# A change to a kernel

A Trainium2 kernel in raw Bass. Each change is traced through the code before it is run; then its result is given, and at the end why.

## The inputs

From the reference program:

~~~python
D_MODEL = 1024
BATCH = 1
SEQ = 512
DEPTH = 2
HEAD_DIM = 64
N_GROUP_HEADS = 4
GROUP_WIDTH = N_GROUP_HEADS * HEAD_DIM
MIX_WIDTH = 4 * GROUP_WIDTH
MLA_Q_RANK = 256
MLA_KV_RANK = 128
MLA_NOPE = 64
MLA_ROPE = 32
MLA_V = 64
SWA_KV_HEADS = 2
SWA_WINDOW = 128
IDX_HEADS = 8
IDX_DIM = 32
DSA_TOPK = 256
FOX_HEADS = 4
D_FF = 4 * D_MODEL
ROPE_THETA = 10000.0
Q_BLOCK = 128
EPS = 1e-6
IN_SPLITS = (
    MLA_Q_RANK, MLA_KV_RANK, MLA_ROPE,
    GROUP_WIDTH, SWA_KV_HEADS * HEAD_DIM, SWA_KV_HEADS * HEAD_DIM,
    GROUP_WIDTH, GROUP_WIDTH, GROUP_WIDTH, IDX_HEADS * IDX_DIM, IDX_DIM, IDX_HEADS,
    GROUP_WIDTH, GROUP_WIDTH, GROUP_WIDTH, FOX_HEADS,
)
IN_WIDTH = sum(IN_SPLITS)
DEPTH_2 = 1
DN_HEADS = 8
DN_DK = 128
DN_DV = 128
DN_QK_WIDTH = DN_HEADS * DN_DK
DN_WIDTH = DN_HEADS * DN_DV
CONV_K = 4
CHUNK = 64
DIL_CONFIGS = ((128, 1), (512, 4), (2048, 16))
HEADS_PER_GROUP = 4
ATTN_HEADS = HEADS_PER_GROUP * len(DIL_CONFIGS)
ATTN_HEAD_DIM = 64
def setup_inputs(seed=0):
    out = dict(first_inputs(seed))
    for name, value in second_inputs(seed + 1).items():
        if name != "x":
            out[name + "_2"] = value
    return out
def setup_inputs(seed=0):
    import zlib
    import numpy as np
    out = dict(_drawn_inputs(seed))
    spreads = {}
    factors = {'mla_q_norm': 8.0,
     'mla_kv_norm': 5.834,
     'swa_sinks': 8.0,
     'fox_b_f': 2.816,
     'norm_w_2': 6.739,
     'ada_b_2': 7.878,
     'a_log_2': 2.984,
     'dn_norm_w_2': 8.0,
     'final_norm_w_2': 2.79}
    for name, (base, spread) in spreads.items():
        noise = np.random.default_rng([zlib.crc32(name.encode()), seed]).standard_normal(out[name].shape)
        drawn = base * np.exp(spread * noise) if base else spread * noise
        out[name] = __import__('jax').numpy.asarray(drawn.astype(out[name].dtype))
    for name, factor in factors.items():
        out[name] = (out[name] * factor).astype(out[name].dtype)
    return out
~~~

## The kernel

This version passes the check below. Parts that the changes do not touch are left out, as marked.

~~~python
import itertools
from contextlib import ExitStack, contextmanager
import numpy as np
import concourse.bass as bass
from concourse import mybir
F32 = mybir.dt.float32
F32R = mybir.dt.float32r
BF16 = mybir.dt.bfloat16
ACT = mybir.ActivationFunctionType
ALU = mybir.AluOpType
AX_X = mybir.AxisListType.X
P = 128
S = 512
D = 1024
T = S // P
KD = D // P
# ... lines 17 to 31 left out
VALUES_W = V_MLA + 256
# ... lines 33 to 40 left out
SPLIT_RING = 3
SLOT = 1056
PAIR_SLOT = 1088
# ... lines 44 to 51 left out
    for _ in range(n):
        pe.matmul(bank[:, 0:P], ident_half[:], ident_half[:], start=True, stop=True)
class WeightRing:
    def __init__(self, nc, ctx):
        self.buf = ctx.enter_context(nc.sbuf_tensor("weight_ring", [P, RING, SLOT], F32))
        self.pairs = ctx.enter_context(nc.sbuf_tensor("weight_pairs", [P, SPLIT_RING, 2, PAIR_SLOT], F32R))
        self.landed = [ctx.enter_context(nc.semaphore(f"weights_landed_{i}")) for i in range(RING)]
        self.rounded = ctx.enter_context(nc.semaphore("weights_rounded"))
        self.split = ctx.enter_context(nc.semaphore("weights_split"))
        self.items_done = ctx.enter_context(nc.semaphore("items_done"))
# ... lines 62 to 72 left out
    def send(self, sp, end):
        self.send_up_to(sp, min(len(self.items), RING + (end - 1 + SPLIT_RING if end else 0)))
# ... lines 75 to 85 left out
    def high(self, act, using):
        while self.n_high < min(len(self.items), using + SPLIT_RING):
            i, n = self.n_high, self.size(self.n_high)
            act.wait_ge(self.landed[i % RING], self.goal[i])
            if i >= SPLIT_RING:
                act.wait_ge(self.items_done, i - SPLIT_RING + 1)
            act.activation(self.pairs[:, i % SPLIT_RING, 0, 0:n], self.buf[:, i % RING, 0:n],
                           ACT.Copy).then_inc(self.rounded, 1)
            self.n_high += 1
    def low(self, dve, using):
        while self.n_low < min(len(self.items), using + SPLIT_RING):
            i, n = self.n_low, self.size(self.n_low)
            dve.wait_ge(self.rounded, i + 1)
            dve.tensor_tensor(self.pairs[:, i % SPLIT_RING, 1, 0:n], self.buf[:, i % RING, 0:n],
                              self.pairs[:, i % SPLIT_RING, 0, 0:n].bitcast(F32), ALU.subtract).then_inc(self.split, 1)
            self.n_low += 1
    def take(self, pe):
        i = self.taken
        self.taken += 1
        pe.wait_ge(self.split, i + 1)
        return [self.pairs[:, i % SPLIT_RING, j, 0:self.size(i)].rearrange("p (k c) -> p k c", k=self.chunks(i))
                for j in (0, 1)]
    def used(self, last_matmul):
        last_matmul.then_inc(self.items_done, 1)
    def sems(self):
        return self.landed + [self.rounded, self.split, self.items_done]
def product(pe, out, lhs, rhs, start, stop):
    pe.matmul(out, lhs[0], rhs[0], start=start, stop=False)
    pe.matmul(out, lhs[0], rhs[1], start=False, stop=False)
    return pe.matmul(out, lhs[1], rhs[0], start=False, stop=stop)
@contextmanager
def stage(nc, names):
    with ExitStack() as ctx:
        sems = [ctx.enter_context(nc.semaphore(n)) for n in names.split()]
        yield sems
        clear(nc, sems)
class Part:
    def __init__(self, nc, ctx):
        self.nc, self.ctx, self.block, self.made = nc, ctx, None, []
    def sems(self, prefix, names):
        made = [self.ctx.enter_context(self.nc.semaphore(f"{prefix}_{n}")) for n in names.split()]
        self.made += made
        return made
# ... lines 129 to 136 left out
def clear(nc, sems):
    nums = sorted(s.num for s in sems)
    starts = [n for n in nums if n - 1 not in nums]
    for start in starts:
        end = start
        while end in nums:
# ... lines 143 to 152 left out
    for side, (high, low) in enumerate(((0, 1), (2, 3))):
# ... lines 154 to 160 left out
def opening(part, nc, sb, psum, weights, x, operand, small, a):
    ident = sb("ident", [P, P])
    ones = sb("ones", [P, P])
    causal = sb("causal", [P, S])
    gate_forms = sb("gate_forms", [P, 8])
    form_rows = nc.inline_tensor(gate_columns(), name="gate_columns")
    ident_half = sb("ident_half", [P, P], BF16)
# ... lines 168 to 178 left out
    with ExitStack() as ctx:
        early = ctx.enter_context(nc.sbuf_tensor("early_root", [P, 1], F32))
        window = ctx.enter_context(nc.sbuf_tensor("window", [P, 2 * P], F32))
# ... lines 182 to 185 left out
        sems, block = part.sems("opening", TAIL_SEMS + " filled cleared masked formed gains_landed vectors_landed others_landed "
                                "vectors_turned stored halved sinks_turned x_landed_0 x_landed_1 x_landed_2 x_landed_3"), part.block
        filled, cleared, masked, formed, gains_landed, vectors_landed, others_landed, vectors_turned, stored, halved = sems[-15:-5]
# ... lines 189 to 288 left out
        def _(pool):
            own = Chain(pool, masked)
            pool.wait_ge(filled, 1)
            own(pool.affine_select(out=ident[:], in_=ident[:], compare_op=ALU.not_equal, fill=1.0, base=0,
                                   pattern=[[-1, P]], channel_multiplier=1))
            pool.wait_ge(filled, 4)
            own(pool.affine_select(out=causal[:], in_=causal[:], compare_op=ALU.is_ge, fill=MASKED, base=S - P,
                                   pattern=[[-1, S]], channel_multiplier=1))
            own(pool.affine_select(out=window[:], in_=window[:], compare_op=ALU.is_ge, fill=MASKED, base=P,
                                   pattern=[[-1, 2 * P]], channel_multiplier=1))
            own(pool.affine_select(out=window[:], in_=window[:], compare_op=ALU.is_gt, fill=MASKED, base=0,
                                   pattern=[[1, 2 * P]], channel_multiplier=-1))
# ... lines 301 to 303 left out
TAIL_SEMS = ("gain_landed tile_done summed gated squared totalled rooted renormed squared_again rooted_again scaled turned "
             "high_rows low_rows tail_own")
class Norm:
    def __init__(self, psum, x, weights, ident, eps, small, work, operand, sems, again=None, ident_half=None):
        self.ident_half = ident_half
        self.SLOTS, self.TURNS = work.shape[1] - 1, 2
        self.psum, self.x, self.weights, self.ident, self.eps = psum, x, weights, ident, eps
        self.rows, self.gain, self.operand = work[:, 0:self.SLOTS, :], work[:, self.SLOTS, :], operand
# ... lines 312 to 385 left out
    def high(self, act, t):
        for b in range(2):
            act.wait_ge(self.turned, 2 * t + b + 1)
            out = self.operand[:, 4 * b:4 * b + 4, 0, t * P:(t + 1) * P]
            if self.again is None:
                act.activation(out, self.bank(t, b), ACT.Copy).then_inc(self.high_rows, 1)
                continue
            for k in range(4):
                copy = act.activation(out[:, k, :], self.bank(t, b)[:, k, :], ACT.Identity,
                                      bias=self.again[1][:, 4 * b + k:4 * b + k + 1])
            copy.then_inc(self.high_rows, 1)
    def low(self, dve, t):
        for b in range(2):
            dve.wait_ge(self.high_rows, 2 * t + b + 1)
            out, high = (self.operand[:, 4 * b:4 * b + 4, j, t * P:(t + 1) * P] for j in (1, 0))
            if self.again is None:
                dve.tensor_tensor(out, self.bank(t, b), high.bitcast(F32), ALU.subtract).then_inc(self.low_rows, 1)
                continue
            for k in range(4):
                rest = dve.scalar_tensor_tensor(out=out[:, k, :], in0=self.bank(t, b)[:, k, :],
                                                scalar=self.again[1][:, 4 * b + k:4 * b + k + 1],
                                                in1=high[:, k, :].bitcast(F32), op0=ALU.add, op1=ALU.subtract)
            rest.then_inc(self.low_rows, 1)
class Residual(Norm):
    def products(self, pe, start, lhs, chunks, per_half, written=None, freed=None, between=None):
        psum, weights = self.psum, self.weights
        if freed is not None:
            pe.wait_ge(*freed[0])
        product_by_tokens(pe, psum, 0, weights, lhs, per_half, chunks, written)
        if freed is not None:
            pe.wait_ge(*freed[1])
        self.second_half(pe, lhs, chunks, per_half, between)
    def second_half(self, pe, lhs, chunks, per_half, between=None):
        psum, weights = self.psum, self.weights
# ... lines 420 to 449 left out
    def add(self, dve, c, t, end, gate=None):
# ... lines 451 to 454 left out
        else:
            dve.wait_ge(self.weights.items_done, end)
        cols = slice(c * 512, (c + 1) * 512)
        prod = self.psum[:, 4 * c + t, :]
        if gate is not None:
# ... lines 460 to 463 left out
            dve.tensor_tensor(buf[:, n % 2, :], prod, row[:, cols], ALU.mult).then_inc(self.gated, 1)
            dve.wait_ge(self.gated, n + 1)
# ... lines 466 to 471 left out
    def finish_dve(self, dve, start, per_half, gate=None, between=None):
        weights, end = self.weights, start + 2 * per_half
# ... lines 474 to 494 left out
    def finish_act(self, act, start, per_half):
        weights, end = self.weights, start + 2 * per_half
# ... lines 497 to 509 left out
        if self.operand is not None:
            weights.high(act, end - SPLIT_RING + 1)
            self.high(act, T - 1)
class Job:
    def __init__(self, scores, width, mask, scale, values, sink=None, sinks=None):
        self.scores, self.width, self.mask, self.scale = scores, width, mask, scale
        self.values, self.sink, self.sinks = values, sink, sinks
# ... lines 517 to 530 stand in the diff
    @block.tensor
    def _(pe):
        def scores(p):
            pair = (2 * p, 2 * p + 1)
            if freed is not None and p < len(freed[1]):
                pe.wait_ge(freed[0], freed[1][p])
            for j in pair:
                if j >= SB:
                    pe.wait_ge(powered, j - SB + 1)
            for i in range(len(jobs[2 * p].scores)):
                for j in pair:
                    lhs, rhs = jobs[j].scores[i]
                    pe.matmul(psum[:, j % SB, 0:jobs[j].width], lhs, rhs, start=(i == 0), stop=False)
            for j in pair:
                first = jobs[j].width - jobs[j].mask.shape[1]
                pe.matmul(psum[:, j % SB, first:jobs[j].width], ident_half[:], jobs[j].mask, start=False,
                          stop=True).then_inc(scored, 1)
        def turn(p):
# ... lines 549 to 568 stand in the diff
                pe.wait_ge(copied_dve, p + 1)
            else:
                pe.wait_ge(copied_act, 2 * p + 2)
            tile = slice(P * (p % T), P * (p % T + 1))
# ... lines 573 to 587 stand in the diff
                for sem, count_needed in values_ready:
                    pe.wait_ge(sem, count_needed)
            if 0 <= p - VALUES < pairs and (p - VALUES) % 2:
                values(p - VALUES - 1)
                values(p - VALUES)
            if p == TURN:
                for sem, count_needed in turns_ready:
                    pe.wait_ge(sem, count_needed)
            if 0 <= p - TURN < pairs:
# ... lines 597 to 602 stand in the diff
        def largest(j):
            dve.wait_ge(scored, j + 1)
            dve.tensor_reduce(stats[:, 4, j:j + 1], psum[:, j % SB, 0:jobs[j].width], AX_X, ALU.max).then_inc(found, 1)
        def shift(j):
            job = jobs[j]
            dve.wait_ge(found, j + 1)
            if job.sink is None:
                dve.tensor_scalar(stats[:, 0, j:j + 1], stats[:, 4, j:j + 1], -job.scale, None,
# ... lines 611 to 614 left out
        def shift_sinks(p):
            js = slice(2 * p, 2 * p + 2)
            dve.wait_ge(shifted, 2 * p + 2)
            dve.tensor_tensor(stats[:, 3, js], stats[:, 0, js], jobs[2 * p].sinks, ALU.subtract).then_inc(sink_shifted, 1)
        def copy(p):
            j = 2 * p + 1
            w = jobs[j].width
# ... lines 622 to 628 stand in the diff
            total = stats[:, 1, js]
            if p in with_sinks:
                dve.wait_ge(sink_powered, with_sinks.index(p) + 1)
                own(dve.tensor_tensor(stats[:, 4, js], total, stats[:, 3, js], ALU.add))
                total = stats[:, 4, js]
            dve.reciprocal(stats[:, 2, js], total).then_inc(inverted, 1)
# ... lines 635 to 641 stand in the diff
            nonlocal n_besides
            for _ in range(times):
                if n_besides < count and n_besides * (needed - 1) < count * (p + 1):
                    if n_besides:
                        dve.wait_ge(besides_done, n_besides)
# ... lines 647 to 650 left out
        for p in range(pairs + STORE + 1):
# ... lines 652 to 662 left out
            if 0 <= p - 1 < pairs:
                invert(p - 1)
            if p == HOLD and held is not None:
                finish_woven(held["dve"])
            if p == HOLD + T and held is not None:
# ... lines 668 to 675 stand in the diff
            js = slice(2 * p, 2 * p + 2)
            act.wait_ge(sink_shifted, with_sinks.index(p) + 1)
            act.activation(stats[:, 3, js], stats[:, 3, js], ACT.Exp).then_inc(sink_powered, 1)
        def power(j):
            job = jobs[j]
# ... lines 681 to 683 left out
            act.activation(probs[:, j % PB, 0:job.width], psum[:, j % SB, 0:job.width], ACT.Exp,
                           bias=stats[:, 0, j:j + 1], scale=job.scale,
                           accum_out=stats[:, 1, j:j + 1]).then_inc(powered, 1)
        def copy(j):
            w = jobs[j].width
# ... lines 689 to 699 stand in the diff
                if not split_copies:
                    copy(2 * (p - TURN) + 1)
            if p < pairs:
                power(2 * p)
                power(2 * p + 1)
                if p in with_sinks:
                    power_sinks(p)
            if p == HOLD and held is not None:
# ... lines 708 to 715 stand in the diff
            for sem, count_needed in ready[T]:
                pool.wait_ge(sem, count_needed)
        for j in range(n):
            pool.wait_ge(inverted, j // 2 + 1)
            rows = probs[:, j % PB, 0:jobs[j].width]
            pool.tensor_scalar(rows, rows, stats[:, 2, j:j + 1], None, ALU.mult).then_inc(normed, 1)
ATTENTION_SEMS = ("scored found shifted powered inverted normed turned copied_act copied_dve valued stored stored_low "
                  "dve_own besides_done sink_shifted sink_powered")
def product_by_tokens(pe, psum, bank, weights, lhs, n_items, chunks, written=None, k=0):
    for i in range(n_items):
        w = weights.take(pe)
        for kk in range(w[0].shape[1]):
# ... lines 728 to 736 left out
def product_by_channels(pe, psum, banks, weights, pair, chunks, written=None, ready=(), between=None):
    k = 0
    for i in range(2):
        w = weights.take(pe)
        n = w[0].shape[1]
        if ready:
            pe.wait_ge(*ready[i])
        for h, bank in enumerate(banks):
# ... lines 745 to 755 left out
def rows(w, k0, kk, c0, c1):
# ... lines 757 to 763 left out
class OutputProducts:
    SLOTS = 3
    HALF = D // 2
    def __init__(self, part, prefix, psum, x, weights, ident, eps, small, gain, scaled, junk, lhs, operand, per_half):
        self.per_half, self.weights, self.lhs, self.psum, self.x = per_half, weights, lhs, psum, x
        self.block, self.ident, self.gain, self.scaled_rows, self.junk = part.block, ident, gain, scaled, junk
# ... lines 770 to 772 left out
        (self.gain_landed, self.tile_done, self.summed, self.scaled, self.squared, self.turned, self.high_rows,
         self.low_rows, self.mean_own) = part.sems(prefix, OUT_SEMS)
# ... lines 775 to 793 left out
    def fill(self, stored_low, banks_freed):
# ... lines 795 to 812 left out
        weights, k = self.weights, 0
# ... lines 814 to 839 left out
    def high(self, act, c, t):
        act.wait_ge(self.turned, T * c + t + 1)
        act.activation(self.operand[:, 4 * c:4 * c + 4, 0, t * P:(t + 1) * P], self.bank(c, t), ACT.Copy).then_inc(self.high_rows, 1)
    def low(self, dve, c, t):
        dve.wait_ge(self.high_rows, T * c + t + 1)
        out, high = (self.operand[:, 4 * c:4 * c + 4, j, t * P:(t + 1) * P] for j in (1, 0))
        dve.tensor_tensor(out, self.bank(c, t), high.bitcast(F32), ALU.subtract).then_inc(self.low_rows, 1)
# ... lines 847 to 867 left out
    def rest(self, rows_read, gain_row):
        start, per_half, weights = self.start, self.per_half, self.weights
        end = start + 2 * per_half
        @self.block.sync
        def _(sp):
            weights.send(sp, start + 1)
            sp.wait_ge(*rows_read)
            sp.dma_start(self.gain, gain_row.to_broadcast([P, D])).then_inc(self.gain_landed, 16)
            weights.send(sp, end - 1)
            sp.wait_ge(self.gain_landed, 16)
        @self.block.tensor
        def _(pe):
            finish_woven(self.first)
            self.second_half(pe)
# ... lines 882 to 935 left out
def layers(nc, psum, x, operand, weights, consts, vectors, plans, small, besides_last, a, first, opened, begin):
    ident, ones, causal, (ident_half, causal_half, window), gate_forms, eps = consts
    all_gains, all_sinks, all_forget_bias = vectors
    table_rows = nc.inline_tensor(tables(), name="position_tables")
    for l, (_, n_out, n_down) in enumerate(plans):
        lay = ExitStack()
        def sb(name, shape, ctx=lay, dtype=F32):
            return ctx.enter_context(nc.sbuf_tensor(f"{name}_{l}", shape, dtype))
# ... lines 944 to 947 left out
        with opened if l == 0 else ExitStack() as whole:
            layer = first if l == 0 else whole.enter_context(part(nc))
            with ExitStack() as mix:
                values = sb("values", [P, T, VALUES_W], mix)
# ... lines 952 to 960 left out
                with ExitStack() as ctx:
                    n_selected, held, scores_ready, turns_ready, values_ready, picked = front(
# ... lines 963 to 970 left out
                with ExitStack() as ctx:
                    jobs = layer_jobs(turned, values, gates, kept, causal_half, window, sinks)
                    n_jobs = len(jobs)
                    stores = [(pair[:, 0, :], lambda bank: bank, pair[:, 1, :]) for pair in lhs]
                    sems = layer.sems(f"mix_{l}", ATTENTION_SEMS)
                    scored, powered, stored_low = sems[0], sems[3], sems[11]
# ... lines 977 to 979 left out
                    probs_t = sb("probs_t", [P, 4, S], ctx)
                    sb("kept_free", [P, T * LATENT_W + TABLE_W - 4 * S], ctx)
                    attention(layer.block, psum, jobs, stores, ident, ident_half, sb("probs", [P, 8, S], ctx), probs_t,
                              sb("stats", [P, 5, n_jobs], ctx), sems,
# ... lines 984 to 987 left out
            besides = besides_last() if last else (None, None)
# ... lines 989 to 1005 left out
class Modulation:
    LAG, SLOTS = 2, 3
# ... lines 1008 to 1013 left out
    def send(self, sp):
        i = self.n_sent
        if i < self.count:
            k, part = i // 3, i % 3
            if i >= self.SLOTS:
                sp.wait_ge(self.added, i - self.SLOTS + 1)
            sp.dma_start(self.buf[:, i % self.SLOTS, :],
                         self.ada[k * P:(k + 1) * P, part * D:(part + 1) * D]).then_inc(self.landed[i % self.SLOTS], 16)
            self.n_sent += 1
# ... lines 1023 to 1036 left out
class UpProjection:
    B = 3
    def __init__(self, psum, weights, turned_x, hidden, n, work, start, sems, summed=None):
        self.summed = summed
        self.psum, self.weights, self.turned_x, self.hidden, self.n, self.start = psum, weights, turned_x, hidden, n, start
        flat = work[:].rearrange("p r d -> p (r d)").rearrange("p (b s) -> p b s", s=S)
        self.relu, self.square = flat[:, 0:self.B], flat[:, self.B:2 * self.B]
        self.rectified, self.squared, self.rounded, self.low = sems
    def products(self, pe, ready=(), between=None):
        for f in range(0, self.n, 2):
            if f >= 8:
                pe.wait_ge(self.rectified, f - 6)
            elif self.summed is not None and f % 4 == 0:
                pe.wait_ge(self.summed, f + 4)
            product_by_channels(pe, self.psum, (f % 8, f % 8 + 1), self.weights, self.turned_x, KD, None,
                                () if f else ready, None if f else between)
# ... lines 1053 to 1056 left out
        weights, B = self.weights, self.B
# ... lines 1058 to 1068 left out
    def rest(self, dve, f):
        dve.wait_ge(self.rounded, f + 1)
        dve.tensor_tensor(self.hidden[:, f, 1, :], self.square[:, f % self.B, :], self.hidden[:, f, 0, :].bitcast(F32),
                          ALU.subtract).then_inc(self.low, 1)
# ... lines 1073 to 1086 left out
def mlp(part, prefix, output, psum, x, weights, operand, hidden, n, work, per_half, ident, ident_half, eps, small, gain_row,
        besides=(None, None)):
# ... lines 1089 to 1092 left out
    end = down + 2 * per_half
# ... lines 1094 to 1096 left out
    sems, block, input_ready = part.sems(prefix, names), part.block, (output.low_rows, 2 * T)
    rectified_1, squared_1, high_1, low_1, summed_1, masked = sems[n_tail:n_tail + 6]
    rectified, squares_done, high, low, biases_landed, rows_ready, columns_ready, bias_own = sems[-8:]
# ... lines 1100 to 1103 left out
        _, masks = besides[0]
# ... lines 1105 to 1136 left out
        def _(pool):
            pool.wait_ge(*input_ready)
            masks(pool, Chain(pool, masked))
# ... lines 1140 to 1170 left out
    def _(pe):
        up_1.products(pe, ((output.low_rows, T), input_ready), output.last_turn)
        for c in range(2):
            pe.wait_ge(rectified_1, n - 4 + 4 * c)
            product_by_tokens(pe, psum, 4 * c, weights, hidden, per_half, n, low_1)
        up.products(pe)
        tail.products(pe, down, hidden, n, per_half, low, ((rectified, n - 4), (rectified, n)), rows_between)
    @block.scalar
    def _(act):
        up_1.rectify(act)
        for i in range(first_down, second):
            weights.high(act, i)
        up.rectify(act)
        tail.finish_act(act, down, per_half)
# ... lines 1185 to 1244 left out
def front(part, prefix, psum, weights, operand, turned, values, lat, gates, chosen, gains, forget_bias, gate_forms, small, ident, ident_half, causal,
# ... lines 1246 to 1275 left out
    sems, block, held = part.sems(prefix, names), part.block, {}
# ... lines 1277 to 1318 left out
        woven(order, dense=dense())
# ... lines 1320 to 1645 left out
    turns_ready = ((tokens_stored, 2 * T + T // 2),)
    values_ready = ((stored_dve, T - T // 2), (values_stored, 2))
# ... lines 1648 to 1660 left out
    jobs = []
    for group in JOB_ORDER:
        for pair in range(2):
# ... lines 1664 to 1702 left out
H = 8
# ... lines 1704 to 1707 left out
GROUPS = 3
# ... lines 1709 to 1732 left out
def convolved_heads(nc, psum, weights, turned_x, q_t, k_t, v_t, k_tok, v_tok, decay, decay_pair, pick_head, beta_t, tok_cols, last_decay, conv_cols,
                    head_vecs, ident, ident_half, work, end, keep):
    before, sums_of_taps, squares, soft, sigmoids, scratch = work
# ... lines 1736 to 1741 left out
    NB, ROWS, TB = 4, 6, (4, 5, 7)
# ... lines 1743 to 1757 left out
        def _(sp):
            sp.dma_start(x_kept[:], x[:]).then_inc(x_stored, 16)
            weights.send(sp, end)
            sp.wait_ge(x_stored, 16)
# ... lines 1762 to 1969 left out
def woven(order, held=None, **programs):
# ... lines 1971 to 1976 left out
def finish_woven(program):
    for _ in program:
        pass
SIZE = 32
BLOCKS = S // SIZE
# ... lines 1982 to 1994 left out
def delta(nc, psum, weights, turned_x, spilled, staging, q_t, k_t, k_tok, v_tok, decay_pair, pick_head, beta_t, tok_cols, last_decay,
# ... lines 1996 to 2001 left out
    NH = H
    NB = P // SIZE
    READ, OUT, ADDED, DENSE, SLOTS = 3, 4, 5, 6, 3
    start = weights.taken
    pairs = n_dense // 2
# ... lines 2007 to 2022 left out
    with stage(nc, "beta_out beta_in formed argued decayed exp_ready lower_ready attn_ready q_decayed blocks_out "
# ... lines 2024 to 2033 left out
        def _(sp):
# ... lines 2035 to 2058 left out
            def back():
                first, rest = slice(0, NB * NH), slice(NB * NH, BLOCKS * NH)
# ... lines 2061 to 2286 left out
        def _(dve):
# ... lines 2288 to 2344 left out
            def scan():
                for i in range(N):
                    t, g = i // G, i % G
                    c = slice(HG * P * g, HG * P * (g + 1))
                    if t:
                        dve.wait_ge(read_state, i - 1)
                        dve.tensor_tensor(v_tok[:, t, c], v_tok[:, t, c], psum[:, READ, :], ALU.subtract).then_inc(u_ready, 1)
                    yield
                    dve.wait_ge(products, i + 1)
# ... lines 2354 to 2373 left out
        def _(pool):
# ... lines 2375 to 2400 left out
                pool.wait_ge(k_ready, i + 1)
                pool.tensor_tensor(kk, kk, spread(tok_cols[:, 3, t, hs], 2, P), ALU.mult).then_inc(k_decayed, 1)
            for i in range(N):
                decay_queries(i)
            for i in range(N):
# ... lines 2406 to 2435 stand in the diff
    return view.rearrange("p (s r) -> p r s", r=DILATION[group])
def in_order(view, group):
    if group == 0:
        return view
    return view.rearrange("p (r s) -> p r s", r=DILATION[group])
def second_items(w_in, w_proj_a, w_proj_b, w_out):
    one = lambda w: w.rearrange("o r c -> (o r) c")
    win, wa, wb, wout = (one(w) for w in (w_in, w_proj_a, w_proj_b, w_out))
    KB = wb.shape[0] // P
# ... lines 2445 to 2452 left out
def second_part(nc, psum, x, turned_x, weights, consts, vectors, masks, plan, small, out, a):
    ident, ones, causal, (ident_half, causal_half, window), gate_forms, eps = consts
    cols, conv_cols, head_vecs, gate_row, silu_c = vectors
    decay_mask, level_masks, window_incl_half, residues_half = masks
    _, n_conv, n_out, KB = plan
    n_conv += weights.taken
    with ExitStack() as all2:
        def sb(name, shape, ctx=all2, dtype=F32):
            return ctx.enter_context(nc.sbuf_tensor(name, shape, dtype))
# ... lines 2462 to 2482 left out
                                    (sb("before", [P, 3, S + 3], c2), sb("tap_sums", [P, 2, S], c2), [b[:, i, :] for b in (sb("squares", [P, 2, S], c2),
                                      x[:, 3, :].rearrange("p (i s) -> p i s", i=2)) for i in range(2)],
                                     sb("soft", [H, 2, S], c2), sb("sigmoids", [2 * H, S], c2)[:],
                                     (x[0:H, 0, :].rearrange("p (a s) -> p a s", a=2), x[0:H, 2, 0:4 * T], x[0:H, 1, 0:S],
                                      x[0:H, 1, S:2 * S])), n_conv, (x, x_kept))
# ... lines 2488 to 2499 left out
        merged = scratch
        with ExitStack() as ctx:
            y_pair = sb("y_pair", [P, KD, 2, S], ctx, F32R)
            q = sb("q_dilated", [P, KB, S], ctx)
            stats = sb("stats_2", [P, 5, 2 * GROUPS * 2 * T], ctx)
            y = x[:].rearrange("p t d -> p (t d)").rearrange("p (c s) -> p c s", s=S)[:, 0:KB, :]
            k = k_t[:, 0:KB, :]
            v = q_t.rearrange("p c s -> p (c s)")[:, 0:T * KB * P].rearrange("p (t c) -> p t c", t=T)
            with part(nc) as merge:
# ... lines 2509 to 2518 stand in the diff
                        merge, scores_done, powers_done, scores_turned, psum, weights, turned_x, q_t, k, spilled[2 * H:2 * H + KB], y, y_pair,
                        stats, q[0:4, 0:GROUPS, :], q[0:4, GROUPS:GROUPS + 2, :], sb("lse_pair", [36, GROUPS, S], c2, F32R)[:],
                        sb("pair", [36, 2, P], c2, F32R)[:], ident, KB)
                merged_and_last_products(
                    merge, gate_stored, banks_weighed, y_low, z_weighted, psum, weights, y_pair, KB, q_t, merged, turned_x, x,
# ... lines 2524 to 2527 left out
def projected_and_gated(part, psum, weights, operand, o_tok, z, y_pair, gate_a, junk, spilled, cols, ident, o_stats, v_t, q, k, v, C):
    base = weights.taken
    pairs = 3 * C // 2
# ... lines 2531 to 2535 left out
    (z_landed, gate_landed, stored, o_squared, o_mean, o_root, o_own, o_scaled, z_ready, turned, gated, high, low, v_turned,
     v_stored, gate_ready) = part.sems("heads", "z_landed gate_landed stored o_squared o_mean o_root o_own o_scaled z_ready "
                                       "turned gated high low v_turned v_stored gate_ready")
    block = part.block
    @block.sync
    def _(sp):
        sp.dma_start(z, spilled[0:H].rearrange("c p s -> p c s")).then_inc(z_landed, 16)
        def dense():
            for d in range(2 * pairs):
                weights.send(sp, base + d + 1)
                if d == 12:
                    sp.wait_ge(turned, H)
                    sp.dma_start(gate_a, spilled[H:2 * H].rearrange("c p s -> p c s")).then_inc(gate_landed, 16)
                yield
        woven(order, dense=dense())
    @block.tensor
    def _(pe):
        def dense():
            for p in range(pairs):
                if p >= 2:
                    pe.wait_ge(stored, 2 * (p - 1))
# ... lines 2557 to 2565 left out
        def gated_steps():
            for _ in range(4):
                yield
            for half in range(2):
                if half == 0:
                    pe.wait_ge(o_scaled, T)
                for h in range(4 * half, 4 * half + 4):
                    if half:
                        pe.wait_ge(gated, h - 3)
# ... lines 2575 to 2591 left out
        woven(order, dense=dense(), gated=gated_steps())
    @block.scalar
    def _(act):
# ... lines 2595 to 2607 left out
        def gated_steps():
# ... lines 2609 to 2622 left out
            for half in range(2):
                yield
                for h in range(4 * half, 4 * half + 4):
                    act.wait_ge(gated, h + 1)
                    act.activation(y_pair[:, h, 0, :], z[:, h, :], ACT.Copy).then_inc(high, 1)
                yield
            act.wait_ge(low, H)
            for c in range(C):
# ... lines 2631 to 2633 left out
                act.activation(v[:, :, c * P:(c + 1) * P], psum[:, 4 + c % 4, :].rearrange("p (t c) -> p t c", t=T),
                               ACT.Copy).then_inc(v_stored, 1)
            yield
            act.wait_ge(gate_landed, 16)
            for h in range(H):
                act.activation(gate_a[:, h, :], gate_a[:, h, :], ACT.Sigmoid).then_inc(gate_ready, 1)
            yield
        woven(order, dense=dense(), gated=gated_steps())
    @block.vector
    def _(dve):
# ... lines 2644 to 2648 left out
        def gated_steps():
# ... lines 2650 to 2660 left out
            for half in range(2):
                for h in range(4 * half, 4 * half + 4):
                    dve.wait_ge(turned, h + 1)
                    dve.wait_ge(z_ready, h + 1)
                    dve.scalar_tensor_tensor(out=z[:, h, :], in0=psum[:, 4 + h % 4, :], scalar=cols[:, 40:41],
                                             in1=z[:, h, :], op0=ALU.mult, op1=ALU.mult).then_inc(gated, 1)
                yield
                for h in range(4 * half, 4 * half + 4):
                    dve.wait_ge(high, h + 1)
                    dve.tensor_tensor(y_pair[:, h, 1, :], z[:, h, :], y_pair[:, h, 0, :].bitcast(F32),
                                      ALU.subtract).then_inc(low, 1)
# ... lines 2672 to 2678 stand in the diff
            for b, i in itertools.product(range(T), (2 * pair, 2 * pair + 1)):
                c = 2 * g + i // 2
                r = 64 * (i % 2)
                blocks = [b] if g else list(range(max(b - 1, 0), b + 1))
                w = len(blocks) * P
                keys = slice(blocks[0] * P, (b + 1) * P)
                mask = (window_incl[:, 2 * P - w:2 * P], causal[:], residues[:])[g]
                jobs.append(Job([(q[r:r + 64, c, b * P:(b + 1) * P], k[r:r + 64, c, keys])], w, mask, 64 ** -0.5,
                                [v[:, kb, c * P + r:c * P + r + 64] for kb in blocks]))
    stores = [(permuted(y[:, c, :], c // 2), lambda bank, g=c // 2: in_order(bank, g), None)
              for c in range(C)]
# ... lines 2690 to 2696 stand in the diff
def gate_and_merge_weights(part, scores_done, powers_done, scores_turned, psum, weights, operand, gate_b, z, spilled_z, y, y_pair, stats, lse, top, lse_pair, pair, ident, C):
    base = weights.taken
    order = GATE_ORDER
    (z_landed, stored, logged, z_ready, weighted, turned, dve_own, summed_lse, lse_high, zeroed, powered, spread_done, weighed, high,
     low) = part.sems("merge", "z_landed stored logged z_ready weighted turned dve_own summed_lse lse_high zeroed powered spread_done "
                      "weighed high low")
    block = part.block
    @block.sync
    def _(sp):
        sp.wait_ge(*scores_done)
        sp.dma_start(z, spilled_z.rearrange("c p s -> p c s")).then_inc(z_landed, 16)
        weights.send(sp, base + KD)
        sp.wait_ge(z_landed, 16)
    @block.tensor
    def _(pe):
        def dense():
            for p in range(KD // 2):
                if p == 0:
                    pe.wait_ge(*powers_done)
                if p >= 2:
                    pe.wait_ge(stored, 2 * (p - 1))
# ... lines 2718 to 2726 left out
        def merge():
# ... lines 2728 to 2753 left out
        woven(order, dense=dense(), merge=merge())
    @block.scalar
    def _(act):
# ... lines 2757 to 2766 left out
        def merge():
# ... lines 2768 to 2786 left out
        woven(order, dense=dense(), merge=merge())
    @block.vector
    def _(dve):
# ... lines 2790 to 2794 left out
        def merge():
# ... lines 2796 to 2824 left out
            def rest(c):
                dve.wait_ge(high, c + 1)
                dve.tensor_tensor(y_pair[:, c, 1, :], y[:, c, :], y_pair[:, c, 0, :].bitcast(F32),
                                  ALU.subtract).then_inc(low, 1)
# ... lines 2829 to 2838 left out
        woven(order, dense=dense(), merge=merge())
    @block.gpsimd
    def _(pool):
        pool.wait_ge(*scores_turned)
        pool.memset(pair.bitcast(F32), 0.0).then_inc(zeroed, 1)
        pool.memset(lse_pair.bitcast(F32), 0.0).then_inc(zeroed, 1)
        for c in range(C):
            pool.wait_ge(z_ready, c + 1)
            pool.tensor_tensor(y[:, c, :], y[:, c, :], z[:, c, :], ALU.mult).then_inc(weighted, 1)
    return stored, weighed, low, weighted
def merged_and_last_products(part, gate_stored, banks_weighed, y_low, z_weighted, psum, weights, y_pair, C, gate_b, merged, operand, x, x_kept, ident, eps, small, work, per_half,
# ... lines 2850 to 2852 left out
    sems = part.sems("last", TAIL_SEMS + " x_landed gate_taken merged_done high low out_landed")
    block = part.block
    x_landed, gate_taken, merged_done, high, low, out_landed = sems[-6:]
    tail = Residual(psum, x, weights, ident, eps, small, work, None, sems[:-6])
    @block.sync
    def _(sp):
        weights.send(sp, start + 1)
        sp.wait_ge(y_low, C)
        sp.dma_start(x[:], x_kept[:]).then_inc(x_landed, 16)
        weights.send(sp, last)
        sp.wait_ge(z_weighted, C)
        tail.load_gain(sp, gain_row)
        weights.send(sp, last + 2 * per_half)
        for t in range(T):
            sp.wait_ge(tail.scaled, t + 1)
            sp.dma_start(out[0, t * P:(t + 1) * P, :], tail.rows[:, t % T, :]).then_inc(out_landed, 16)
        sp.wait_ge(out_landed, 16 * T)
    @block.tensor
    def _(pe):
        for c in range(0, KD, 2):
            if c < 4:
                pe.wait_ge(gate_stored, 6 + c)
            else:
                pe.wait_ge(banks_weighed, C)
            product_by_channels(pe, psum, (c, c + 1), weights, y_pair, C, y_low if c == 0 else None)
        tail.products(pe, last, operand, KD, per_half, low, ((gate_taken, T), (gate_taken, KD)))
    @block.scalar
    def _(act):
        def round_merged(c):
            act.wait_ge(merged_done, c + 1)
            act.activation(operand[:, c, 0, :], merged[:, c, :], ACT.Copy).then_inc(high, 1)
        for c in range(KD):
            weights.high(act, start + c)
            if c >= 2:
                round_merged(c - 2)
        round_merged(KD - 2)
        round_merged(KD - 1)
        tail.finish_act(act, last, per_half)
    @block.vector
    def _(dve):
        def rest(c):
            dve.wait_ge(high, c + 1)
            dve.tensor_tensor(operand[:, c, 1, :], merged[:, c, :], operand[:, c, 0, :].bitcast(F32),
                              ALU.subtract).then_inc(low, 1)
# ... lines 2897 to 2908 left out
def program(nc, a, out):
    with ExitStack() as ctx:
        def sb(name, shape, dtype=F32, ctx=ctx):
            return ctx.enter_context(nc.sbuf_tensor(name, shape, dtype))
        psum = ctx.enter_context(nc.psum_tensor("psum", [P, 8, 512], F32))
        x = sb("x_stream", [P, T, D])
        weights = WeightRing(nc, ctx)
# ... lines 2916 to 2918 left out
        weights.restart([i for plan in plans for i in plan[0]] + plan_2[0])
# ... lines 2920 to 2933 left out
                return ((modulation, second_masks(*masks, sb("window_incl", [P, 2 * P], ctx=own), sb("residues", [P, P], ctx=own))),
                        (modulation, consts[1], vectors_2[0], modulated, vectors_2[3],
                         (a["ada_b_2"][:, D:2 * D], a["norm_w_2"], a["ada_b_2"][:, 2 * D:3 * D])))
# ... lines 2937 to 2956 left out
~~~

## The check

Each version is built for the chip and then run in the instruction-level simulator with its race detector on. The run must end, and the outputs must be finite and agree with the reference within bounds. A version can fail by a data race, a semaphore race, a deadlock, NaN or inf, wrong values, a read of memory that it has not written, or a refusal by the build. The simulator fills memory that was never written with NaN and refuses most reads of bytes that still belong to an earlier tile.

## Change 1, to the kernel above

~~~diff
--- before.py
+++ after.py
@@ -517,14 +517,16 @@
 RUN = 8
 HOLD, TURN, VALUES, STORE = 1, 3, 4, 8
 def attention(block, psum, jobs, stores, ident, ident_half, probs, probs_t, stats, sems, besides=None, ready={},
-              freed=None, turns_ready=(), values_ready=(), held=None, fill=None):
+              freed=None, turns_ready=(), values_ready=(), held=None, fill=None, dense=None):
     (scored, found, shifted, powered, inverted, normed, turned, copied_act, copied_dve, valued, stored, stored_low,
      dve_own, besides_done, sink_shifted, sink_powered) = sems
     in_pairs = stores[0][2] is not None
     split_copies = besides is None
     n, pairs, runs = len(jobs), len(jobs) // 2, len(jobs) // RUN
     SB, PB = 4, probs.shape[1]
-    TB, OUT = 4, 6
+    TB, OUT, N_OUT = (4, 6, 2) if dense is None else (4, 5, 1)
+    def turned_bank(j, w):
+        return psum[:, TB + j % 2, 0:w] if dense is None else psum[:, TB, S // 2 * (j % 2):S // 2 * (j % 2) + w]
     with_sinks = [p for p in range(pairs) if jobs[2 * p].sinks is not None]
     def at_run(p, lag):
         return (p - lag) // 4 if p >= lag and (p - lag) % 4 == 0 and (p - lag) // 4 < runs else None
@@ -549,20 +551,19 @@
             for j in (2 * p, 2 * p + 1):
                 pe.wait_ge(normed, j + 1)
                 if p:
-                    if split_copies and j % 2:
+                    if split_copies:
                         pe.wait_ge(copied_dve, p)
-                    elif split_copies:
                         pe.wait_ge(copied_act, p)
                     else:
                         pe.wait_ge(copied_act, j - 1)
                 for b in range(jobs[j].width // P):
-                    mm = pe.transpose(psum[:, TB + j % 2, b * P:(b + 1) * P],
+                    mm = pe.transpose(turned_bank(j, jobs[j].width)[:, b * P:(b + 1) * P],
                                       probs[:, j % PB, b * P:(b + 1) * P], ident[:])
                 mm.then_inc(turned, 1)
         def values(p):
             run = 2 * p // RUN
-            if run >= 2 and 2 * p % RUN == 0:
-                pe.wait_ge(stored_low if in_pairs else stored, run - 1)
+            if run >= N_OUT and 2 * p % RUN == 0:
+                pe.wait_ge(stored_low if in_pairs else stored, run - N_OUT + 1)
             pair = (2 * p, 2 * p + 1)
             if split_copies:
                 pe.wait_ge(copied_act, p + 1)
@@ -573,15 +574,20 @@
             nb = len(jobs[2 * p].values)
             for b in range(nb):
                 for h, j in enumerate(pair):
-                    mm = pe.matmul(psum[64 * h:64 * h + 64, OUT + run % 2, tile], jobs[j].values[b],
+                    mm = pe.matmul(psum[64 * h:64 * h + 64, OUT + run % N_OUT, tile], jobs[j].values[b],
                                    probs_t[:, j % 4, b * P:(b + 1) * P], start=(b == 0), stop=(b == nb - 1))
                     if b == nb - 1:
                         mm.then_inc(valued, 1)
+        slices = None if dense is None else dense["pe"](pe)
+        if dense is not None:
+            next(slices)
         for p in range(pairs + STORE + 1):
             for sem, count_needed in ready.get(p, ()):
                 pe.wait_ge(sem, count_needed)
             if p < pairs:
                 scores(p)
+            if dense is not None:
+                next(slices, None)
             if p == HOLD and held is not None:
                 finish_woven(held["pe"])
             if p == VALUES + 1:
@@ -597,6 +603,8 @@
                 turn(p - TURN)
             if fill is not None and p in range(pairs, pairs + TURN):
                 fill(pe)
+        if dense is not None:
+            finish_woven(slices)
     @block.vector
     def _(dve):
         own = Chain(dve, dve_own)
@@ -622,7 +630,7 @@
             dve.wait_ge(turned, j + 1)
             if p >= 2:
                 dve.wait_ge(valued, j - 3)
-            dve.tensor_copy(probs_t[:, j % 4, 0:w], psum[:, TB + 1, 0:w]).then_inc(copied_dve, 1)
+            dve.tensor_copy(probs_t[:, j % 4, 0:w], turned_bank(j, w)).then_inc(copied_dve, 1)
         def invert(p):
             js = slice(2 * p, 2 * p + 2)
             dve.wait_ge(powered, 2 * p + 2)
@@ -635,7 +643,8 @@
         def store_low(run):
             dve.wait_ge(stored, run + 1)
             high, _, low = stores[run]
-            dve.tensor_tensor(low, psum[:, OUT + run % 2, :], high.bitcast(F32), ALU.subtract).then_inc(stored_low, 1)
+            dve.tensor_tensor(low, psum[:, OUT + run % N_OUT, :], high.bitcast(F32), ALU.subtract).then_inc(stored_low, 1)
+        slices = None if dense is None else dense["dve"](dve)
         count, step, needed, picked = besides or (0, None, 0, None)
         n_besides = 0
         def beside(p, times):
@@ -668,8 +677,12 @@
                 held["low"](dve)
             if split_copies and 0 <= p - TURN < pairs:
                 copy(p - TURN)
+            if dense is not None:
+                next(slices, None)
             if in_pairs and at_run(p, STORE) is not None:
                 store_low(at_run(p, STORE))
+        if dense is not None:
+            finish_woven(slices)
     @block.scalar
     def _(act):
         def power_sinks(p):
@@ -689,11 +702,12 @@
             act.wait_ge(turned, j + 1)
             if j >= 4:
                 act.wait_ge(valued, j - 3)
-            act.activation(probs_t[:, j % 4, 0:w], psum[:, TB + j % 2, 0:w], ACT.Copy).then_inc(copied_act, 1)
+            act.activation(probs_t[:, j % 4, 0:w], turned_bank(j, w), ACT.Copy).then_inc(copied_act, 1)
         def store(run):
             act.wait_ge(valued, RUN * (run + 1))
             out, bank_view, _ = stores[run]
-            act.activation(out, bank_view(psum[:, OUT + run % 2, :]), ACT.Copy).then_inc(stored, 1)
+            act.activation(out, bank_view(psum[:, OUT + run % N_OUT, :]), ACT.Copy).then_inc(stored, 1)
+        slices = None if dense is None else dense["act"](act)
         for p in range(pairs + STORE + 1):
             if 0 <= p - TURN < pairs:
                 copy(2 * (p - TURN))
@@ -708,8 +722,12 @@
                 finish_woven(held["act"])
             if p == HOLD + T and held is not None:
                 held["high"](act)
+            if dense is not None:
+                next(slices, None)
             if at_run(p, STORE) is not None:
                 store(at_run(p, STORE))
+        if dense is not None:
+            finish_woven(slices)
     @block.gpsimd
     def _(pool):
         if T in ready:
@@ -2406,30 +2424,55 @@
                 operands(i)
 def row_gate_products(part, psum, weights, pair, pair_ready, merged, gate_ready, bank_free):
     start = weights.taken
-    end = start + KD
-    times_done, = part.sems("rows", "times_done")
-    block = part.block
-    @block.sync
+    BANK, SLICES = 6, KD
+    first_done, gated = part.sems("rows", "first_done gated")
+    @part.block.sync
     def _(sp):
-        weights.send(sp, end)
-    @block.tensor
-    def _(pe):
+        weights.send(sp, start + KD)
+    def products(pe):
         pe.wait_ge(*pair_ready)
-        for c in range(0, KD, 2):
-            pe.wait_ge(*bank_free[c // 2])
-            product_by_channels(pe, psum, ((c + 4) % 8, (c + 5) % 8), weights, pair, KD)
-    @block.scalar
-    def _(act):
-        for c in range(KD):
-            weights.high(act, start + c + 1)
-    @block.vector
-    def _(dve):
-        for c in range(KD):
-            weights.low(dve, start + c + 1)
-            dve.wait_ge(weights.items_done, start + 2 * (c // 2) + 2)
+        pe.wait_ge(*bank_free)
+        for p in range(KD // 2):
+            for i in range(2):
+                w = weights.take(pe)
+                for h in range(2):
+                    if i == 0 and p:
+                        pe.wait_ge(gated, 2 * (p - 1) + h + 1)
+                    for kk in range(KD // 2):
+                        k = i * (KD // 2) + kk
+                        mm = product(pe, psum[:, BANK + h, :], [w[j][:, kk, h * P:(h + 1) * P] for j in (0, 1)],
+                                     [pair[:, k, j, :] for j in (0, 1)], start=(k == 0), stop=(k == KD - 1))
+                        if kk == KD // 2 - 1:
+                            if h:
+                                weights.used(mm)
+                            elif i:
+                                mm.then_inc(first_done, 1)
+                        if kk % 2:
+                            yield
+    def high(act):
+        for p in range(KD // 2):
+            for m in range(SLICES):
+                if m % (SLICES // 2) == 0:
+                    weights.high(act, start + 2 * p + 2 * m // SLICES + 1)
+                yield
+    def rest(dve):
+        def gate(c):
             dve.wait_ge(gate_ready, c + 1)
-            dve.tensor_tensor(merged[:, c, :], psum[:, (c + 4) % 8, :], merged[:, c, :], ALU.mult).then_inc(times_done, 1)
-    return times_done
+            dve.tensor_tensor(merged[:, c, :], psum[:, BANK + c % 2, :], merged[:, c, :], ALU.mult).then_inc(gated, 1)
+        for p in range(KD // 2):
+            for m in range(SLICES):
+                if m % (SLICES // 2) == 0:
+                    weights.low(dve, start + 2 * p + 2 * m // SLICES + 1)
+                if m == 1 and p:
+                    dve.wait_ge(weights.items_done, start + 2 * p)
+                    gate(2 * p - 1)
+                if m == 3 * SLICES // 4:
+                    dve.wait_ge(first_done, p + 1)
+                    gate(2 * p)
+                yield
+        dve.wait_ge(weights.items_done, start + KD)
+        gate(KD - 1)
+    return dict(pe=products, act=high, dve=rest)
 def permuted(view, group):
     if group == 0:
         return view
@@ -2509,10 +2552,9 @@
                 stored, v_stored, low, gate_ready = projected_and_gated(
                     merge, psum, weights, turned_x, v_tok, q_t, y_pair, merged, k_t.rearrange("p c s -> p (c s)"), spilled, cols,
                     ident, sb("o_stats", [P, 4, T * H], ctx), y, q, k, v, KB)
-                times_done = row_gate_products(merge, psum, weights, y_pair, (low, H), merged, gate_ready,
-                                               ((v_stored, KB), (v_stored, KB), (stored, 3 * KB), (stored, 3 * KB)))
+                row_gates = row_gate_products(merge, psum, weights, y_pair, (low, H), merged, gate_ready, (v_stored, KB))
                 scores_done, powers_done, scores_turned = dilated_attention(
-                    merge, {0: ((stored, 3 * KB), (v_stored, KB))}, (times_done, (KD - 2, KD)), psum, q, k, v, y, stats, KB,
+                    merge, {0: ((stored, 3 * KB), (v_stored, KB))}, row_gates, psum, q, k, v, y, stats, KB,
                     window_incl_half, causal_half, residues_half, ident, ident_half, sb)
                 with ExitStack() as c2:
                     gate_stored, banks_weighed, y_low, z_weighted = gate_and_merge_weights(
@@ -2672,7 +2714,7 @@
                 yield
         woven(order, dense=dense(), gated=gated_steps())
     return stored, v_stored, low, gate_ready
-def dilated_attention(part, ready, freed, psum, q, k, v, y, stats, C, window_incl, causal, residues, ident, ident_half, sb):
+def dilated_attention(part, ready, dense, psum, q, k, v, y, stats, C, window_incl, causal, residues, ident, ident_half, sb):
     jobs = []
     for g in range(GROUPS):
         for pair in range(2):
@@ -2690,7 +2732,7 @@
     sems = part.sems("dilated", ATTENTION_SEMS)
     with ExitStack() as c2:
         attention(part.block, psum, jobs, stores, ident, ident_half, sb("probs2", [P, 8, 2 * P], c2),
-                  sb("probs_t2", [P, 4, 2 * P], c2), stats, sems, None, ready, freed)
+                  sb("probs_t2", [P, 4, 2 * P], c2), stats, sems, None, ready, dense=dense)
     scored, powered, turned = sems[0], sems[3], sems[6]
     return (scored, len(jobs)), (powered, len(jobs)), (turned, len(jobs))
 GATE_ORDER = "dense merge dense merge dense merge dense merge dense merge dense merge dense merge dense".split()
~~~

### Trace

1. Hunks in order.
- `attention` gains `dense`. With it, `TB, OUT, N_OUT = (4, 5, 1)`, and `turned_bank` places both transposes of a pair in bank 4, at columns 0 and 256.
- `turn` now waits on both `copied_dve` and `copied_act`. `values` gates on `run - N_OUT + 1` and writes bank 5.
- PE, DVE and ACT each step a generator once per trip and drain it at the end. PE also steps once before trip 0.
- DVE `copy`, ACT `copy`, `store` and `store_low` take the new bank expressions.
- `row_gate_products` becomes three generators over banks 6 and 7, with semaphores `first_done` and `gated`. Its SP block still sends up to `start + KD`.
- The caller passes `row_gates` in place of `freed`, and `dilated_attention` forwards it as `dense`.

2. Shapes. Shapes. C = KB = 6, from `DIL_CONFIGS` of 3 groups with 2 chunks each. There are 3 · 2 · 8 = 48 jobs, 24 pairs and 6 runs of 8. Job width is at most 256, and `S // 2` is 256, so a half bank holds one job. Columns 256 to 511 are inside the 512 fp32 of the bank. No space grows. All reads of PSUM are by ACT or DVE, and each DVE gate has one PSUM input and one SBUF input, which is legal.

3. Output bank 5. Run 1 begins at PE pair 4 and waits `stored` >= 1. ACT stores run 0 at trip 8, after `valued` 8. PE issues `values(4)` at trip 9, and the wait is met by ACT trip 8. The chunks after it follow the same pattern, so the byte reuse is ordered. `in_pairs` is false here because `stores` carries None.

4. Bank 4. `turn(p)` increments `turned` after job 2p, and ACT's `act.wait_ge(turned, j + 1)` then lets it read columns 0 to 255. PE meanwhile may transpose job 2p+1 into columns 256 and up of the same bank, with nothing but `normed` between. DVE's copy of job 2p+1 is likewise unordered with ACT's copy of job 2p. The PSUM page of the Trainium skill says that two engines on one bank and quadrant at once collide even at disjoint columns. The bytes themselves are disjoint, and whether the accesses meet in time depends on the schedule. This stays open as a possible conflict from trip 3 on.

5. Former `freed` waits. Scores used to wait on `times_done` for banks 0 to 3. Gates now live in banks 6 and 7, and `ready[0]` still waits `(stored, 3 * KB)` and `(v_stored, KB)` before `scores(0)`. The first gate slice waits `pair_ready` and `bank_free` = `(v_stored, KB)`. The v copies use banks 4 + c % 4, c = 0 to 5, so banks 6 and 7 are drained by those stores. That closes.

6. PE slices by hand. An item has h = 0, 1 and kk = 0 to 3, with a yield at odd kk, so four slices per item and eight per p. Slice 0 runs before the loop, and slice k at trip k-1. ACT and DVE run slice k at trip k.

7. First ring step. ACT slice 0 calls `weights.high(act, start + 1)`, whose bound is `using + SPLIT_RING` = start + 4, so it reaches item start+3. That item waits `items_done` >= start + 1. PE finishes item 0 in slice 3, trip 2. On the way `scores(2)` needs `powered` 2, given by ACT at trip 0 before its slice. This resolves, assuming item start was already split by the earlier part; those calls are in left-out lines.

8. Second ring step. ACT slice 4 (trip 4) asks for item start+4, which waits `items_done` >= start + 2. PE completes item 1 in slice 7, trip 6. `scores(6)` needs `powered` 10, which ACT's `power(9)` gives in trip 4 before its slice. `values(0)` and `values(1)` at trip 5 need two copies from each side, made by trip 4. `turn(2)` needs `normed` 6, from `invert(2)` at trip 3. This resolves too. (DVE's handling of largest and shift is partly left out.)

9. First gate. DVE slice 6 waits `first_done` 1, which PE raises in slice 5, and then gates c = 0: `gated` = 1. PE slice 8 begins p = 1, i = 0, h = 0 and waits `gated` >= 2·0+0+1 = 1. That is met.

10. Third ring step: can it complete?
- ACT slice 8 has p = 1, m = 0: `start + 2 * p + 2 * m // SLICES + 1` = start + 3. The loop reaches i = start + 5 and waits `items_done` >= i - 2 = start + 3, meaning item start+2 must be used up.
- Item start+2 is PE's p = 1, i = 0. Its increment is `if h: weights.used(mm)`, after the h = 1 products.
- Before those, PE waits `gated` >= 2·0 + 1 + 1 = 2.
- The second `gated` increment is `gate(1)`, in DVE's `if m == 1 and p`, slice 9.
- DVE must first pass slice 8, `weights.low(dve, start + 3)`, which handles i = start + 5 and waits `rounded` >= start + 6. ACT makes that increment only after its own wait above.

11. Can anything break that ring? Item start+5 could have been rounded earlier only if `items_done` had already reached start + 3, and that count comes only after item start+2's h = 1 products. Earlier calls cap at start + 2 for `using`, reaching start+4. `min(len(self.items), ...)` does not cut it off, since the row gates alone own items start to start+7. Moving the trips relative to one another changes nothing, because DVE order is slice 8 before slice 9 on one queue. PE waits for `gated` 2, DVE for `rounded` start + 6, and ACT for `items_done` start + 3, for ever.

12. The old code had no such edge. Its PE products never waited on a gate, so `low` before the gate was harmless. The new two-bank reuse adds PE's dependence on DVE.

13. Weighing. The cycle in step 10 holds on every schedule, around trips 8 and 9. The shared bank 4 of step 4 could be reported earlier, at trip 3, but needs the accesses to be judged per bank and to overlap. The certain fault is ranked first: the run is expected to stop with PE, ACT and DVE waiting on each other, and a bank conflict is the next most likely report.

Verdict before the run: it deadlocks (chance of passing: 4 in 100).

### Result

The version failed with a data race.

~~~text
PsumBankConflict: PSUM bank conflict (core 0): Activation READ(psum) and the earlier PE WRITE(psum) both use PSUM bank 4, partitions 0-31, and nothing orders them: the earlier instruction is PE instruction #8504 and engine Activation is only synchronized with PE instructions through #8503.
Prior Instruction I-17982 :  PE Matmult wait:S[dilated_normed]>=2 out=[dt.float32@psum_set+2304:[[4096, 128], [1, 128]]] in=[dt.float32@ident_set:[[128, 128], [1, 128]], dt.float32@probs2_set+256:[[2048, 128], [1, 128]]] start_tensor_calc=True stop_tensor_calc=True is_transpose=True tile_size=(128, 128) tile_position=(0, 0)  update:S[dilated_turned]++1
Current Instruction I-18961 : ACT Activation wait:S[dilated_turned]>=1 out=[dt.float32@probs_t2_set:[[1024, 128], [1, 128]]] in=[dt.float32@psum_set+2048:[[4096, 128], [1, 128]], 0, 1, 0] func=ActivationFunctionType.Copy  update:S[dilated_copied_act]++1
~~~

## Trying a fix

Step 4 found it: job 1's transpose (PE #8504, `normed` >= 2, offset 2304, column 256 of bank 4) overlaps ACT's copy of job 0 (`turned` >= 1, offset 2048). The copies need both transposes finished and an order between themselves. Step 10's ring is also cut.

~~~diff
--- before.py
+++ after.py
@@ -629,4 +629,6 @@
             w = jobs[j].width
             dve.wait_ge(turned, j + 1)
+            if dense is not None:
+                dve.wait_ge(copied_act, p + 1)
             if p >= 2:
                 dve.wait_ge(valued, j - 3)
@@ -678,8 +680,8 @@
             if split_copies and 0 <= p - TURN < pairs:
                 copy(p - TURN)
+            if in_pairs and at_run(p, STORE) is not None:
+                store_low(at_run(p, STORE))
             if dense is not None:
                 next(slices, None)
-            if in_pairs and at_run(p, STORE) is not None:
-                store_low(at_run(p, STORE))
         if dense is not None:
             finish_woven(slices)
@@ -700,5 +702,5 @@
         def copy(j):
             w = jobs[j].width
-            act.wait_ge(turned, j + 1)
+            act.wait_ge(turned, j + 1 if dense is None else j + 2)
             if j >= 4:
                 act.wait_ge(valued, j - 3)
@@ -723,8 +725,8 @@
             if p == HOLD + T and held is not None:
                 held["high"](act)
+            if at_run(p, STORE) is not None:
+                store(at_run(p, STORE))
             if dense is not None:
                 next(slices, None)
-            if at_run(p, STORE) is not None:
-                store(at_run(p, STORE))
         if dense is not None:
             finish_woven(slices)
@@ -2462,9 +2464,9 @@
         for p in range(KD // 2):
             for m in range(SLICES):
+                if m == 0 and p:
+                    dve.wait_ge(weights.items_done, start + 2 * p)
+                    gate(2 * p - 1)
                 if m % (SLICES // 2) == 0:
                     weights.low(dve, start + 2 * p + 2 * m // SLICES + 1)
-                if m == 1 and p:
-                    dve.wait_ge(weights.items_done, start + 2 * p)
-                    gate(2 * p - 1)
                 if m == 3 * SLICES // 4:
                     dve.wait_ge(first_done, p + 1)
~~~

Bank 4 now passes from PE to ACT to DVE and back. `gate(1)` precedes the blocking `low`. A second ring is cut: ACT's slice 8 needs PE's slice 11 at trip 10, but `values(4)` at trip 9 needs `store(0)`, which stood behind that slice. PE's lead of two trips then needs only earlier counts. The main risk is the left-out merge code, which may reuse banks 5 to 7 without an order after the last gate or store. Chance of passing: 77 in 100.

The patched version passed the check.

The run confirms that the patched waits close the bank 4 report; both ring cuts were untested alone, and the patched version was not run on a chip. It cures the fault, giving up ACT's copy beside PE's second transpose and the two copies side by side. "overlaps ACT's copy" says too much: the message shows missing order, not a meeting in time. The `store_low` hunk has no effect here, since `in_pairs` is false.

## Why change 1 failed

The Trainium skill's PSUM page decides: guard by bank and quadrant, reads against reads included, and disjoint columns still collide. Before the change each job of a pair had its own bank; the waits added in `turn` guard only against the previous pair's readers. On a chip the page gives `PSUM_COLLISION`, status 1004 and wrong read data when accesses meet; how often they would is not run.

The trace in hindsight. Step 4 found the pair but left it "open as a possible conflict", since it asked whether the accesses meet in time. The checker reports on missing order alone: `turned` >= 1 covers job 0's transpose but not job 1's, and no wait holds job 1's transpose behind the copy of job 0.

Step 13 then ranked the ring of step 10 first. The unordered pair occurs at trip 3 and the ring closes only around trips 8 and 9, so the race is met first even if both are certain. The ring recounts correctly, but the failing run stopped before it, and the patched version moves `gate(2 * p - 1)` ahead of `weights.low`, so no run shows it.

Step 3 missed a second such edge when it called the `stored` wait "met by ACT trip 8". In trip 8 of the failing version ACT calls `next(slices, None)` before `store(0)`. Slice 8 waits for item start+2, which PE finishes in slice 11, trip 10, after `values(4)` in trip 9 has waited for `stored` 1.

To carry over. When a change packs two tiles into the same quadrants of one PSUM bank, check that every two accesses to them from different engines are ordered, in either direction, whether or not they share columns and even if both are reads. When two faults stand, rank first the one whose instructions come earlier, and count a missing order as a report without asking for overlap in time.
